# A change to a kernel

A Trainium2 kernel in raw Bass. Each change is traced through the code before it is run; then its result is given, and at the end why.

## The inputs

From the reference program:

~~~python
D_MODEL = 1024
BATCH = 1
SEQ = 128
DEPTH = 2
DEC_BATCH = 1
DEC_SEQ = 512
PAST_LEN = 128
GRID_W = 64
HEAD_DIM = 64
N_GROUPS = 4
GROUP_WIDTH = D_MODEL // N_GROUPS
N_HEADS = GROUP_WIDTH // HEAD_DIM
D_FF = ((8 * D_MODEL // 3 + 255) // 256) * 256
N_MOD = 9
GLA_RANK = 16
GLA_TAU = 16.0
CHUNK = 64
Q_BLOCK = 128
NA_KH = 8
NA_KW = 16
NA_QC = 16
NA_KCB = NA_QC + NA_KW
ROPE_BASE = 10000.0
EPS = 1e-6
SPLIT_SIZES = (GROUP_WIDTH,) * 4 + (2 * GLA_RANK,) + (GROUP_WIDTH,) * 3 + (GROUP_WIDTH,) * 4 + (2 * N_HEADS, 2 * N_HEADS) + (GROUP_WIDTH,) * 4
N_IN = sum(SPLIT_SIZES)
SPLIT_POINTS = tuple(int(s) for s in np.cumsum(SPLIT_SIZES)[:-1])
kernel_name = 'hybrid_diffusion_step'
~~~

The reference program's inputs, by name, type and shape:

~~~text
x_prompt: float32 [1, 128, 1024]
x_sample: float32 [1, 512, 1024]
cache_na_k: float32 [1, 2, 4, 128, 64]
cache_na_v: float32 [1, 2, 4, 128, 64]
state_gla: float32 [1, 2, 2, 4, 64, 64]
state_mlstm_C: float32 [1, 2, 2, 4, 64, 64]
state_mlstm_n: float32 [1, 2, 2, 4, 64]
state_mlstm_m: float32 [1, 2, 2, 4]
state_ret: float32 [1, 2, 2, 4, 64, 64]
c: float32 [1, 1024]
c_ctx: float32 [1024]
w_mod: float32 [2, 1024, 9216]
b_mod: float32 [2, 9216]
norm_w: float32 [2, 6, 1024]
ffn_w1: float32 [2, 2, 1024, 2816]
ffn_w3: float32 [2, 2, 1024, 2816]
ffn_w2: float32 [2, 2, 2816, 1024]
w_in: float32 [2, 1024, 3888]
w_out: float32 [2, 1024, 1024]
gla_w_a2: float32 [2, 2, 16, 256]
gla_b_a: float32 [2, 2, 256]
gla_norm_w: float32 [2, 64]
na_rpb: float32 [2, 4, 15, 31]
mlstm_b_i: float32 [2, 2, 4]
mlstm_b_f: float32 [2, 2, 4]
ret_decay: float32 [2, 2, 4]
ret_norm_w: float32 [2, 64]
~~~

## The kernel

This version passes the check below. Parts that the changes do not touch are left out, as marked.

~~~python
import concourse.bass as bass
from concourse import mybir
from contextlib import ExitStack
FP = mybir.dt.float32
FR = mybir.dt.float32r
ALU = mybir.AluOpType
ACT = mybir.ActivationFunctionType
AXX = mybir.AxisListType.X
P = 128
DM = 1024
KT = DM // P
SEQ, DEC = 128, 512
NTOK = SEQ + DEC
NT = NTOK // P
HALF = NTOK // 2
DEPTH = 2
FF = 2816
FT = FF // P
HD = 64
# ... lines 20 to 23 left out
GF_T = FT // 2
SLOTS = 2
SLOT_W = 2 * DM
PARTS = 4
# ... lines 28 to 33 left out
MOD_U = 3 * KT // 2
U_FFN = (MOD_U, 0, 0)
GRP_U = (GF_T + MOD_U + KT, 0, GF_T + KT)
U_GATES = U_FFN[0] + 2 * GRP_U[0]
# ... lines 38 to 42 left out
U_O2 = U_O1 + 4
U_FFN = (MOD_U, 0, U_O2 + 1)
# ... lines 45 to 59 stand in the diff
PRE = [[("pre", 2 * z + f, a) for f in range(2) for a in range(2)] for z in range(2)]
PIECES = []
# ... lines 62 to 70 left out
FILL = {(0, 0): (1, 1, 1, 1, 1, 1, 1), (0, 1): (5, 1, 1, 1, 1, 1, 1),
        (1, 0): (4, 1, 1, 1, 1, 0, 0), (1, 1): (0, 1, 1, 0, 1, 0, 0),
# ... lines 73 to 83 stand in the diff
for _name, _w in (("bmod", 9 * KT), ("normw", 6 * KT), ("ba", 4), ("gb", 1), ("m0", 1), ("rd", 12),
                  ("gnw", HD), ("rnw", HD), ("kc", 2 * P), ("vc", GW)):
    PARAMS[_name] = (_at, _w)
    _at += _w
PARAM_W = _at
class Signals:
    def __init__(self, new, l):
        self.loaded = [new(f"slot{i}_loaded{l}") for i in range(SLOTS)]
# ... lines 92 to 94 left out
        self.split_done = new(f"split_done{l}")
# ... lines 96 to 116 left out
        self.unit_done = new(f"unit_done{l}")
        self.unit_evac = new(f"unit_evac{l}")
        self.par_loaded = new(f"par_loaded{l}")
        self.mod_ready = new(f"mod_ready{l}")
# ... lines 121 to 123 left out
        self.rstd_ready = new(f"rstd_ready{l}")
# ... lines 125 to 149 left out
def build(nc, I, O):
    ctx = ExitStack()
    with ctx:
        def sb(name, words):
            return ctx.enter_context(nc.sbuf_tensor(name, [P, words], FP))
        x_flat = sb("xT", KT * NTOK)[:, :]
        xT = x_flat.rearrange("p (k n) -> p k n", k=KT)
        spill = nc.dram_tensor("spill", (P, KT, NTOK), FP, kind="Internal").ap()
        raw = sb("raw", SLOTS * SLOT_W)
        const = sb("const", CONST_W)
        par = sb("par", PARAM_W)
# ... lines 161 to 164 left out
        rstd = sb("rstd", NTOK)
        small = sb("small", 256)
        def split_sb(name, words):
# ... lines 168 to 174 stand in the diff
        arena = sb("arena", ARENA_W)
        a2 = nc.alloc_sbuf_tensor_at("hidden", [P, 2, GF_T * NTOK], FR, offset=arena_at)[:, :, :]\
            .rearrange("p s (k n) -> p s k n", k=GF_T)
        ps = ctx.enter_context(nc.psum_tensor("ps", [P, 8 * BANK], FP))
        def C(name, parts=P):
            a, w = CONSTS[name]
            return const[0:parts, a:a + w]
        def W(name, parts=P):
            a, w = PARAMS[name]
            return par[0:parts, a:a + w]
        def area(a, w):
            return arena[:, a:a + w]
        def tiles(ap, n):
            return ap.rearrange("p (t n) -> p t n", t=n)
        sqb = area(2 * GF_T * NTOK, NTOK)
        mrow = area(2 * GF_T * NTOK + NTOK, 256)
        yT = tiles(area(ARENA_W - KT * NTOK, KT * NTOK), KT)
# ... lines 192 to 221 left out
        qk2 = nc.alloc_sbuf_tensor_at("na_qk", [P, 2, 4 * NTOK], FR, offset=arena_at + 4 * 5144)[:, :, :]\
            .rearrange("p s (f n) -> p s f n", f=4)
        kc2 = nc.alloc_sbuf_tensor_at("na_kc", [P, 2, 2 * P], FR, offset=arena_at + 4 * 14456)[:, :, :]\
# ... lines 225 to 227 left out
        SB = [area(2560 + NTOK * i, NTOK) for i in (0, 1)]
        cat.append(tiles(area(3864, 1280), 2))
        PT = [tiles(area(14968, NTOK), NT), RQK[:, :, GW:GW + P]]
        rpb = area(10832, NH * 14 * HD)
        ident, ones = C("ident"), C("ones")
        causal = C("causal").rearrange("p (z i) -> p z i", z=2)
# ... lines 234 to 240 stand in the diff
        p_done = once("p_done")
        a_done = once("a_done")
        o_done = once("o_done")
        ot_done = once("ot_done")
        wl_done = once("wl_done")
        w_ready = once("w_ready")
        na_s = once("na_s")
        na_read = once("na_read")
        na_max = once("na_max")
        na_e = once("na_e")
        na_n = once("na_n")
        na_pt = once("na_pt")
        na_ptc = once("na_ptc")
        na_o = once("na_o")
        na_oc = once("na_oc")
        split_begun = once("split_begun")
        turn_begun = once("turn_begun")
        gate_pre = once("gate_pre")
        gate_sp = once("gate_sp")
        gate_log = once("gate_log")
        gate_exp = once("gate_exp")
        gate_t = once("gate_t")
        gate_cols = once("gate_cols")
        signals = [Signals(once, l) for l in range(DEPTH)]
        whole = lambda n: n if n <= U_GATES else n - N_PIECE_UNITS
        UD = lambda n: whole(n) + 1 + SLOTS
        EV = lambda n: whole(n) + 1 + 2
        BANK_OF = lambda p: (6 + p % 2) * BANK
# ... lines 269 to 275 stand in the diff
        R = lambda l, g, z, t: ((3 * l + g) * 2 + z) * NT + t + 1
        BLOCKS = lambda l, n: l * NT * NH + n
# ... lines 278 to 281 left out
        def acc(base):
            return ps[:, base:base + 2 * BANK].rearrange("p (a n) -> p a n", a=2)[:, :, 0:HALF]
# ... lines 284 to 295 stand in the diff
        with nc.Block() as block:
# ... lines 297 to 303 stand in the diff
                act.wait_ge(cond_loaded, 16)
                act.activation(cond, cond, ACT.Silu).then_inc(cond_ready, 1)
# ... lines 306 to 308 left out
                nc.vector.memset(ps[:, :], 0.0)
        with nc.Block() as block:
# ... lines 311 to 345 stand in the diff
                                if grp:
                                    load(n, SLOT_W, I["w_mod"][lm, m0])
                                    load(n + 1, SLOT_W, I["w13"][l, f0])
                                load(n + 2, SLOT_W, I["w_mod"][lm, m0 + 1])
                                with sp.Fori(0, GF_T - 1) as i:
                                    load(n + 3, SLOT_W, I["w13"][l, i + (f0 + 1)], i, ds=1)
                                    load(n + 4, SLOT_W, I["w_mod"][lm, i + (m0 + 2)], i)
                                n += GF_T + MOD_U
                            else:
                                with sp.Fori(0, GF_T // 2) as i:
                                    for u in range(2):
                                        load(n + u, SLOT_W, I["w13"][l, i * 2 + (f0 + u)], i)
# ... lines 358 to 366 stand in the diff
                            load(U_GATES, KT * 96, I["w_gates"][l])
                            for q in range(15):
                                load(U_C + q, SLOT_W, I["w_in"][l, q])
                            for q in range(4):
                                load(U_O1 + q, 6 * 256, I["w_out1"][l, q])
                            load(U_O2, SLOT_W, I["w_out2"][l])
            @block.gpsimd
# ... lines 374 to 383 stand in the diff
                            pool.wait_ge(sig.dense_done, AFTER[SPLIT[l][k - SLOTS]])
                        elif k >= SLOTS:
                            pool.wait_ge(sig.unit_done, i * du + UD(SPLIT[l][k - SLOTS]))
                        pool.sem_inc(split_begun, 1)
                        w, src = split_ap(l, n, words), slot_ap(l, n, words)
                        step = words // PARTS
                        for q in range(PARTS):
                            at = slice(q * step, (q + 1) * step)
                            nc.gpsimd.tensor_scalar(w[:, 0, at], src[:, at], 1.0, 1.0, ALU.mult, ALU.mult)\
                                .then_inc(sig.pool_hi, 1)
                        for q in range(PARTS):
                            at = slice(q * step, (q + 1) * step)
                            pool.wait_ge(sig.pool_hi, i * (2 * PARTS) + (k * PARTS + q + 1))
                            nc.gpsimd.tensor_tensor(w[:, 1, at], src[:, at], w[:, 0, at].bitcast(FP), ALU.subtract)\
                                .then_inc(sig.split_done, 1)
# ... lines 399 to 415 stand in the diff
                            split(U_GATES, KT * 96)
                            for q in range(15):
                                split(U_C + q, SLOT_W)
                            for q in range(4):
                                split(U_O1 + q, 6 * 256)
                            split(U_O2, SLOT_W)
            @block.tensor
            def _(pe):
                for l, sig in enumerate(signals):
                    mm = pe.matmul
                    pe.sem_inc(sig.unit_done, SLOTS + FIRST_U[l])
                    if l:
                        pe.sem_inc(sig.mtr_done, MOD_U)
                    def claim(n, i=0, du=2):
                        pe.wait_ge(sig.split_done, i * (2 * PARTS) + SD(l, n))
                        pe.wait_ge(sig.unit_evac, i * du + (whole(n) + 1))
                        return half(n)
                    def three_pass(out, w, x, first, last):
                        mm(out, w[0], x[0], start=first, stop=False)
# ... lines 435 to 441 stand in the diff
                            strip = slice(k % 4 * 32, k % 4 * 32 + 2)
                            last = mm(ps[strip, half(n):half(n) + 256], cond[:, k, :], w[:, k, :],
                                      start=k < 4, stop=k >= 4)
                        last.then_inc(sig.unit_done, 1)
                    def mod_turn(n, q, i=0):
                        pe.wait_ge(sig.mrow_ready, i + (q + 1))
                        pe.sem_inc(turn_begun, 1)
                        for m in range(2):
                            c = half(n) + BANK + 2 * m
                            last = mm(ps[:, c:c + 2], mrow[:, m * P:(m + 1) * P], C("pick"), start=True, stop=True)
                        last.then_inc(sig.mtr_done, 1)
                    def sums(v, n=None):
                        if n:
                            pe.wait_ge(sig.unit_evac, EV(n - 1))
                        if v % 2 == 0 and (v or l):
                            for k in range(KT):
                                pe.wait_ge(sig.sq_ready, KT * v + k + 1)
                                for a in range(2):
                                    last = mm(ps[:, (2 + a) * BANK:(2 + a) * BANK + HALF], ones, yT[:, k, a * HALF:(a + 1) * HALF],
                                              start=k == 0, stop=k == KT - 1)
                        else:
                            pe.wait_ge(sig.acc_add, KT * ((v + 1) // 2 + 1))
                            for a in range(2):
                                last = mm(ps[:, (2 + a) * BANK:(2 + a) * BANK + HALF], ones, rstd[:, a * HALF:(a + 1) * HALF],
                                          start=True, stop=True)
                        last.then_inc(sig.ss_done, 1)
                        if v or l:
                            pe.wait_ge(sig.rstd_ready, v + 1)
# ... lines 470 to 482 left out
                    def first_products(s, base, blocks):
# ... lines 484 to 491 left out
                        last.then_inc(sig.unit_done, 1)
                    def up_weights(n):
                        w = split_ap(l, n, SLOT_W).rearrange("p s (b k c) -> p s b k c", b=2, k=KT)
                        return w[:, :, 0], w[:, :, 1]
                    def up(n, i=0, du=2, between=None):
                        base = claim(n, i, du)
                        gate, value = up_weights(n)
                        feature_major(base, gate, h2)
                        if between:
                            between()
                        feature_major(base + 2 * BANK, value, h2).then_inc(sig.unit_done, 1)
                    def down(n, i=0, between=None, need=None):
                        base = claim(n, i)
                        w = split_ap(l, n, GF_T * P).rearrange("p s (f c) -> p s f c", f=GF_T)
# ... lines 506 to 514 stand in the diff
                            turn = (lambda: mod_turn(n, q)) if mods else None
                            if grp:
                                up(f, between=turn)
                            else:
                                first_products(s, claim(f), up_weights(f))
                                if turn:
                                    turn()
                            if mods:
                                mod(n + 2)
                                with pe.Fori(0, GF_T // 2) as i:
                                    for u in range(2):
                                        m = n + 2 + 2 * u
                                        up(m + 1, i, 4, lambda: mod_turn(m, q + 1 + u, i * 2))
                                        mod(m + 2, i, 4)
                                n += GF_T + MOD_U
                                turn = lambda: mod_turn(n - 1, q + GF_T)
                            else:
                                with pe.Fori(0, GF_T // 2) as i:
                                    for u in range(2):
                                        up(n + 1 + u, i)
                                n += GF_T
                                turn = None
# ... lines 537 to 545 stand in the diff
                        base = claim(U_GATES)
                        w = split_ap(l, U_GATES, KT * 96).rearrange("p s (k c) -> p s k c", k=KT)
                        first_products(1, base, (w,))
                    line = iter(range(len(PIECES)))
                    def dense(count):
                        for _ in range(count):
# ... lines 552 to 562 left out
                            pe.wait_ge(sig.split_done, SD(l, n))
# ... lines 564 to 646 left out
                    def concat(c):
                        pe.wait_ge(sig.fin_ready, c)
# ... lines 649 to 666 stand in the diff
                    ffn(0, 0)
                    sums(1, U_GATES)
                    sums(2, U_GATES)
# ... lines 670 to 680 left out
                    for z in range(2):
                        for f in range(2):
                            c = BANK + (z * 2 + f) * NT
                            for a in range(2):
                                row = z * NH + 2 * f + a
                                last = mm(ps[a * HD:(a + 1) * HD, c:c + NT],
                                          ident[0:8, row:row + 1].to_broadcast([8, HD]),
# ... lines 688 to 799 left out
                    pe.wait_ge(sig.split_done, SD(l, U_O2))
# ... lines 801 to 820 left out
            def _(act):
                for l, sig in enumerate(signals):
# ... lines 823 to 826 left out
                    def norm(v, n0):
                        for k in range(KT):
                            if v % 2 == 0:
                                if v:
                                    act.wait_ge(sig.x_ready, KT * (v // 2 - 1) + k + 1)
                                elif l:
                                    act.wait_ge(signals[l - 1].x_ready, 2 * KT + k + 1)
# ... lines 834 to 855 left out
                        fn(rstd[:, :], rstd[:, :], ACT.Exp, scale=-0.5).then_inc(sig.rstd_ready, 1)
                    def modulate(s):
                        for k in range(KT):
                            act.wait_ge(sig.hmul_ready, KT * s + k + 1)
                            for c, cols in enumerate((slice(0, SEQ), slice(SEQ, NTOK))):
                                last = fn(h2[:, 0, k, cols], yT[:, k, cols], ACT.Identity,
                                          bias=modS[:, 3 * KT * s + k, c:c + 1])
                            last.then_inc(sig.h_hi, 1)
                    def ffn(s, j):
                        def one(n, i2, f, count, per):
                            act.wait_ge(sig.a_lo, i2 * per + (count + 1))
                            act.wait_ge(sig.unit_done, i2 * 2 + UD(n))
# ... lines 868 to 870 left out
                        act.preload_act_table_set("silu_and_others")
                        if s:
# ... lines 873 to 879 stand in the diff
                                with act.Fori(0, GF_T) as i:
                                    one(n + 1, i, hi[:, bass.ds(i * NTOK, NTOK)], c, 1)
                            else:
                                with act.Fori(0, GF_T // 2) as i:
                                    for u in range(2):
                                        one(n + u, i, hi[:, bass.ds(i * (2 * NTOK) + u * NTOK, NTOK)], c + u, 2)
                                one(n + GF_T - 1, 0, a2[:, 0, GF_T - 1, :], c + GF_T - 1, 0)
                    tail = iter(range(len(PIECES)))
                    def drain(count):
                        for _ in range(count):
                            p = next(tail)
                            n, kind, i, j = PIECES[p]
                            act.wait_ge(sig.dense_done, p + 1)
                            cols = slice(j * HALF, (j + 1) * HALF)
                            src = ps[:, BANK_OF(p):BANK_OF(p) + (HALF if kind != "tok" else j * GW)]
                            if kind == "pre":
                                z, f = i // 2, i % 2
                                b = W("ba")[:, i:i + 1]
                                fn(tiles(KA[z], 2)[:, f, cols], src, ACT.Abs, bias=b)
                                last = fn(tiles(QA[z], 2)[:, f, cols], src, ACT.Identity, bias=b)
                            elif kind == "tok":
                                dst = {U_C + 2: None, U_C + 3: Oc, U_A: Va, U_A + 3: Ga, U_D: RQK[:, :, 0:GW],
                                       U_D + 1: RQK[:, :, GW:2 * GW], U_D + 2: Vd, U_D + 3: Gd, U_B + 2: Vn}[n]
                                if n == U_C + 2:
                                    last = fn(Vc[:, i:i + j, :, 0:HD],
                                              src.rearrange("p (t h e) -> p t h e", t=j, h=NH), ACT.Copy)
                                else:
                                    if len(dst.shape) == 2:
                                        dst = tiles(dst, NT)
                                    last = fn(dst[:, i:i + j, :], tiles(src, j), ACT.Copy,
                                              scale=QSCALE if n == U_D else 1.0)
                            elif n in (U_B, U_B + 1):
                                f = 2 * (n - U_B) + i
                                if n == U_B + 1 and j == 0:
                                    act.wait_ge(sig.qd_ready, 2)
                                    fn(knew[:, i, :], src[:, 0:P], ACT.Copy)
                                fn(qk2[:, 0, f, cols], src, ACT.Copy, scale=QSCALE if n == U_B else 1.0)\
                                    .then_inc(sig.dense_hi, 1)
                                continue
                            else:
                                dst = {U_C: FM[:, i, cols], U_C + 1: FM[:, 2 + i, cols], U_A + 1: FMa[:, i, cols],
                                       U_A + 2: FMa[:, 2 + i, cols]}.get(n)
                                if n >= U_O1:
                                    dst = yT[:, 2 * (n - U_O1) + i, cols]
                                last = fn(dst, src, ACT.Copy, scale=QSCALE if n in (U_C, U_A + 1) else 1.0)
                            last.then_inc(sig.dense_act, 1)
# ... lines 926 to 949 left out
                    def state_in(g, z):
# ... lines 951 to 953 left out
                        src = I["st_c"][l, z] if g == G_C else I["st_ad"][l, 0 if g == G_A else 1, z]
# ... lines 955 to 964 left out
                        fn(d, d, ACT.Exp, scale=1.0 / TAU).then_inc(sig.ae_ready, 1)
# ... lines 966 to 972 stand in the diff
                    norm(1, U_GATES - KT)
# ... lines 974 to 976 left out
                    act.dma_start(wa2[64:96, :], I["wa2"][l]).then_inc(sig.wa2_loaded, 16)
# ... lines 978 to 1071 left out
                    act.dma_start(rpb, I["rpb"][l]).then_inc(sig.rpb_loaded, 16)
# ... lines 1073 to 1108 left out
                    norm(5, U_ALL[l] - KT)
            @block.vector
            def _(dve):
                for l, sig in enumerate(signals):
                    V = nc.vector
                    dve.sem_inc(sig.unit_evac, 2 + FIRST_U[l])
                    if l:
                        dve.sem_inc(sig.mrow_ready, MOD_U)
                        dve.sem_inc(sig.acc_add, KT)
                    dve.sem_inc(sig.a_lo, 1)
                    V.memset(small[:, 0:255], 0.0)
# ... lines 1120 to 1126 stand in the diff
                        dve.wait_ge(sig.unit_done, i2 * 2 + UD(n))
                        V.tensor_copy(mrow, ps[:, half(n):half(n) + 256]).then_inc(sig.mrow_ready, 1)
                    def mod_cols(n, q, i1=0, m0=0):
                        dve.wait_ge(sig.mtr_done, i1 + (q + 1))
                        m = i1 * 2 + (2 * q - m0)
                        V.tensor_tensor(modS[:, bass.ds(m, 2), :], tiles(ps[:, half(n) + BANK:half(n) + BANK + 4], 2),
                                        par[:, bass.ds(m + PARAMS["bmod"][0], 2)]
                                        .unsqueeze(2).to_broadcast([P, 2, 2]), ALU.add).then_inc(sig.unit_evac, 1)
                    def mod_gates(s, sig):
                        m0 = 3 * KT * s
                        g = normw[:, 2 * s + 1, :].unsqueeze(2).to_broadcast([P, KT, 2])
                        V.scalar_tensor_tensor(gg_all[:, s], modS[:, m0 + 2 * KT:m0 + 3 * KT, :],
                                               1.0 if s == 1 else 0.5, g, ALU.mult, ALU.mult).then_inc(sig.gate_ready, 1)
                    def mod_scales(s, sig):
                        m0 = 3 * KT * s
                        g = normw[:, 2 * s, :].unsqueeze(2).to_broadcast([P, KT, 2])
                        V.scalar_tensor_tensor(gs_all[:, s], modS[:, m0 + KT:m0 + 2 * KT, :], 1.0, g,
                                               ALU.add, ALU.mult).then_inc(sig.mod_ready, 1)
# ... lines 1145 to 1153 left out
                    def norm_step(s, k):
                        parts = tuple(enumerate((slice(0, SEQ), slice(SEQ, NTOK))))
                        if k < KT:
                            for c, cols in parts:
                                last = V.scalar_tensor_tensor(yT[:, k, cols], xT[:, k, cols], gs_all[:, s, k, c:c + 1],
                                                              rstd[:, cols], ALU.mult, ALU.mult)
                            last.then_inc(sig.hmul_ready, 1)
                        if k:
                            m = k - 1
                            dve.wait_ge(sig.h_hi, KT * s + m + 1)
                            for c, cols in parts:
                                last = V.scalar_tensor_tensor(h2[:, 1, m, cols], yT[:, m, cols],
                                                              modS[:, 3 * KT * s + m, c:c + 1],
                                                              h2[:, 0, m, cols].bitcast(FP), ALU.add, ALU.subtract)
                            last.then_inc(sig.h_ready, 1)
                    def norm_in(s):
                        dve.wait_ge(sig.mod_ready, s + 1)
                        dve.wait_ge(sig.rstd_ready, 2 * s + 1)
                        for k in range(KT + 1):
                            norm_step(s, k)
                    def norm_out(s):
                        dve.wait_ge(sig.rstd_ready, 2 * s + 2)
                        for k in range(KT + 1):
                            if k < KT:
                                dve.wait_ge(sig.y_scaled, KT * s + k + 1)
                                V.tensor_tensor(yT[:, k, :], yT[:, k, :], rstd[:, :], ALU.mult).then_inc(sig.y_norm, 1)
                            if k:
                                dve.wait_ge(sig.y_norm, KT * s + k)
                                V.tensor_tensor(xT[:, k - 1, :], xT[:, k - 1, :], yT[:, k - 1, :], ALU.add)\
                                    .then_inc(sig.x_ready, 1)
                    def ffn(s, j):
                        lo, hi = (a2[:, p].rearrange("p k n -> p (k n)") for p in (1, 0))
                        def one(n, i2, at, count, per):
# ... lines 1187 to 1190 left out
                            V.tensor_tensor(lo[:, at], rstd[:, :], hi[:, at].bitcast(FP), ALU.subtract)\
                                .then_inc(sig.a_lo, 1)
                        def down(n, i2, dst, grp):
                            dve.wait_ge(sig.unit_done, i2 * 2 + UD(n))
                            dst = dst.rearrange("p (a n) -> p a n", a=2)
                            if grp == 0:
                                last = V.tensor_copy(dst, acc(half(n)))
                            else:
                                last = V.tensor_tensor(dst, dst, acc(half(n)), ALU.add)
# ... lines 1200 to 1209 stand in the diff
                                with dve.Fori(0, GF_T) as i:
                                    mod_cols(n, q, i, m0)
                                    one(n + 1, i, bass.ds(i * NTOK, NTOK), c, 1)
                                    mod_rows(n + 2, i)
                                mod_cols(n + 2 * GF_T, q + GF_T, 0, m0)
                                n += GF_T + MOD_U
                            else:
                                with dve.Fori(0, GF_T // 2) as i:
                                    for u in range(2):
# ... lines 1219 to 1232 stand in the diff
                    lower = iter([p for p in range(len(PIECES)) if BY_DVE[p]])
                    def lows(count):
                        for _ in range(count):
# ... lines 1236 to 1240 left out
                            V.scalar_tensor_tensor(qk2[:, 1, f, cols], ps[:, BANK_OF(p):BANK_OF(p) + HALF],
                                                   QSCALE if n == U_B else 1.0, qk2[:, 0, f, cols].bitcast(FP),
                                                   ALU.mult, ALU.subtract).then_inc(sig.dense_dve, 1)
                    def scan_group(g, z, bmask, decay, between=None):
# ... lines 1245 to 1358 left out
                        V.tensor_tensor(OTh, OTh, gate.rearrange("p (a e) -> p a e", e=HD), ALU.mult)\
                            .then_inc(sig.fin_ready, 1)
# ... lines 1361 to 1390 stand in the diff
                    dve.drain()
                    mod_scales(1, sig)
                    mod_scales(2, sig)
                    mod_gates(1, sig)
                    mod_gates(2, sig)
                    norm_out(0)
                    norm_in(1)
                    dve.wait_ge(sig.unit_done, UD(U_GATES))
# ... lines 1399 to 1410 left out
                    m0 = W("m0")
                    carry = C("carry")
# ... lines 1413 to 1493 left out
                    rope = C("rope").rearrange("p (t s e) -> p t s e", t=NT, s=2)
# ... lines 1495 to 1558 left out
                    def na_in(b):
# ... lines 1560 to 1569 left out
                        else:
                            m = (h * 14 + 6 - 2 * (t - 1)) * HD
                            V.tensor_tensor(s[:, 0:DEC], ps[:, c:c + DEC], rpb[:, m:m + DEC], ALU.add)
                            V.tensor_copy(s[:, DEC:NTOK], ps[:, d:d + P]).then_inc(na_read, 1)
# ... lines 1574 to 1603 left out
                            V.tensor_tensor(r3, r3, C("namask").unsqueeze(1).to_broadcast([P, 14 * NH, HD]), ALU.add)
# ... lines 1605 to 1623 left out
        with nc.Block() as block:
            @block.sync
            def _(sp):
                sp.dma_start(O["y"], xT).then_inc(y_out, 16)
                sp.wait_ge(y_out, 16)
def constants():
    import numpy as np
    c = np.zeros((P, CONST_W), np.float32)
    def put(name, a):
        at, w = CONSTS[name]
# ... lines 1634 to 1646 left out
    put("namask", np.tile(np.where((k >= lo) & (k < lo + WIN), 0.0, NEG), (2, 1)))
    j = i[:, None]
    causal = np.stack([i[None] >= j, i[None] <= j], 1)
# ... lines 1650 to 1659 left out
def lay_out(v):
# ... lines 1661 to 1677 left out
    at = np.concatenate([[0], np.cumsum(sizes)])
# ... lines 1679 to 1727 left out
def kernel(**inputs):
# ... lines 1729 to 1733 left out
    I = {k: nc.dram_tensor("in_" + k, a.shape, FP, kind="ExternalInput").ap() for k, a in arrays.items()}
# ... lines 1735 to 1749 left out
~~~

## The check

Each version is built for the chip and then run in the instruction-level simulator with its race detector on. The run must end, and the outputs must be finite and agree with the reference within bounds. A version can fail by a data race, a semaphore race, a deadlock, NaN or inf, wrong values, a read of memory that it has not written, or a refusal by the build. The simulator fills memory that was never written with NaN and refuses most reads of bytes that still belong to an earlier tile.

## Change 1, to the kernel above

~~~diff
--- before.py
+++ after.py
@@ -45,15 +45,29 @@
 U_ALL = [U_FFN[2] + 2 * GRP_U[2] + (MOD_U if _l + 1 < DEPTH else 0) for _l in range(DEPTH)]
 FIRST_U = [0] + [MOD_U] * (DEPTH - 1)
 N_PIECE_UNITS = U_O2 + 1 - U_C
+FIRST = KT
+EXTRA = MOD_U - FIRST
+def begins(l, s, grp):
+    if (l, s, grp) == (0, 0, 0):
+        return FIRST
+    return U_FFN[s] + grp * GRP_U[s]
+def mod_before(l, s, grp):
+    if s:
+        return 3 * MOD_U
+    return (FIRST if l == 0 else MOD_U) if grp == 0 else 2 * MOD_U
+def extras(l, s, grp):
+    return EXTRA if (l, s, grp) == (0, 0, 0) else 0
 def has_mods(l, s, grp):
     return s == 0 or (s == 2 and grp == 1 and l + 1 < DEPTH)
 SPLIT = []
 for _l in range(DEPTH):
-    _mods = set(range(MOD_U))
+    _mods = set(range(FIRST if _l == 0 else MOD_U))
     for _s in (0, 2):
         for _g in range(2):
             if has_mods(_l, _s, _g):
-                _mods |= {U_FFN[_s] + _g * GRP_U[_s] + 2 * _m for _m in range(MOD_U)}
+                _n = begins(_l, _s, _g)
+                _mods |= {_n + 2 * _m for _m in range(MOD_U)}
+                _mods |= {_n + GF_T + MOD_U + 1 + 2 * _m for _m in range(extras(_l, _s, _g))}
     SPLIT.append([n for n in range(U_ALL[_l]) if n not in _mods])
 FEAT = [("feat", m, a) for m in range(2) for a in range(2)]
 TOK = [("tok", 0, 2), ("tok", 2, 2), ("tok", 4, 1)]
@@ -73,11 +87,12 @@
         (2, 0): (0, 1, 1, 1, 1, 0, 0), (2, 1): (0, 1, 1, 1, 1, 0, 0)}
 CONSTS = {}
 _at = 0
-for _name, _w in (("ident", P), ("ones", P), ("rope", NT * 2 * HD), ("namask", HD), ("causal", 2 * P),
+for _name, _w in (("pick", 2), ("ones", P), ("ident", P), ("rope", NT * 2 * HD), ("namask", HD), ("causal", 2 * P),
                   ("anti", 2 * P), ("block", P), ("blockn", SW), ("diff", 2 * P), ("posrow", 2 * P),
-                  ("poscol", 2), ("carry", NTOK), ("pick", 2)):
+                  ("poscol", 2), ("carry", NTOK)):
     CONSTS[_name] = (_at, _w)
     _at += _w
+CONST_A = CONSTS["ident"][0]
 CONST_W = _at
 PARAMS = {}
 _at = 0
@@ -168,7 +183,7 @@
             return ctx.enter_context(nc.sbuf_tensor(name, [P, 2, words], FR))
         h2 = split_sb("h2", KT * NTOK)[:, :, :].rearrange("p s (k n) -> p s k n", k=KT)
         w_split = [split_sb("wsplit0", SLOT_W)]
-        first_raw = nc.alloc_sbuf_tensor_at("first_raw", [P, SLOTS * SLOT_W], FP, offset=-(-nc.sbuf_base // 32) * 32)
+        first_raw = nc.alloc_sbuf_tensor_at("first_raw", [P, FIRST * SLOT_W], FP, offset=-(-nc.sbuf_base // 32) * 32)
         w_split.append(split_sb("wsplit1", SLOT_W))
         ARENA_W = 20736
         arena_at = -(-nc.sbuf_base // 32) * 32
@@ -234,7 +249,8 @@
         anti = C("anti").rearrange("p (z i) -> p z i", z=2)
         once = lambda name: ctx.enter_context(nc.semaphore(name))
         cond_loaded, const_loaded, x_loaded = once("cond_loaded"), once("const_loaded"), once("x_loaded")
-        first_loaded = [once(f"first{i}_loaded") for i in range(SLOTS)]
+        sums_loaded = once("sums_loaded")
+        first_loaded = [once(f"first{i}_loaded") for i in range(FIRST // 2)]
         cond_ready, y_out = once("cond_ready"), once("y_out")
         u_done = once("u_done")
         t_done = once("t_done")
@@ -269,7 +285,8 @@
         N_DVE = [sum(BY_DVE[:p + 1]) for p in range(len(PIECES))]
         N_ACT = [p + 1 - N_DVE[p] for p in range(len(PIECES))]
         slot = lambda l, n: (n + l) % SLOTS
-        use = lambda n: 16 * ((n if n < MOD_U else n - MOD_U) // SLOTS + 1)
+        ring0 = lambda l: MOD_U if l else FIRST
+        use = lambda l, n: 32 if first(l, n) else 16 * ((n - ring0(l)) // SLOTS + 1)
         SD = lambda l, n: PARTS * (SPLIT[l].index(n) + 1)
         half = lambda n: (n % 2) * 4 * BANK
         G_C, G_A, G_D = 0, 1, 2
@@ -284,12 +301,12 @@
         def halves(ap):
             return ap.rearrange("p (a n) -> p a n", a=2)
         def first(l, n):
-            return l == 0 and n < MOD_U
+            return l == 0 and n < FIRST
         def slot_ap(l, n, words):
-            ring = first_raw if first(l, n) else raw
-            return ring[:, slot(l, n) * SLOT_W:slot(l, n) * SLOT_W + words]
+            ring, at = (first_raw, n) if first(l, n) else (raw, slot(l, n))
+            return ring[:, at * SLOT_W:at * SLOT_W + words]
         def arrival(l, n):
-            return (first_loaded if first(l, n) else signals[l].loaded)[slot(l, n)]
+            return first_loaded[n // 2] if first(l, n) else signals[l].loaded[slot(l, n)]
         def split_ap(l, n, words):
             at = SPLIT[l].index(n) + sum(len(SPLIT[i]) for i in range(l))
             return w_split[at % SLOTS][:, :, 0:words]
@@ -297,7 +314,16 @@
             @block.sync
             def _(sp):
                 sp.dma_start(cond, I["cond"]).then_inc(cond_loaded, 16)
-                sp.dma_start(const[:, :], I["const"]).then_inc(const_loaded, 16)
+                sp.dma_start(const[:, 0:CONST_A], I["const"][:, 0:CONST_A]).then_inc(sums_loaded, 16)
+                for n in range(FIRST):
+                    sp.dma_start(slot_ap(0, n, SLOT_W), I["w_mod"][0, n]).then_inc(arrival(0, n), 16)
+                    if n == 0:
+                        sp.dma_start(par[:, :], I["par"][0]).then_inc(signals[0].par_loaded, 16)
+                    if n == 3:
+                        sp.dma_start(slot_ap(0, FIRST + 1, SLOT_W), I["w13"][0, 0])\
+                            .then_inc(arrival(0, FIRST + 1), 16)
+                sp.dma_start(slot_ap(0, FIRST, SLOT_W), I["w_mod"][0, FIRST]).then_inc(arrival(0, FIRST), 16)
+                sp.dma_start(const[:, CONST_A:CONST_W], I["const"][:, CONST_A:CONST_W]).then_inc(const_loaded, 16)
             @block.scalar
             def _(act):
                 act.dma_start(xT, I["x"]).then_inc(x_loaded, 16)
@@ -311,35 +337,24 @@
             @block.sync
             def _(sp):
                 for l, sig in enumerate(signals):
-                    if l == 0:
-                        sp.dma_start(par[:, :], I["par"][l]).then_inc(sig.par_loaded, 16)
                     def load(n, words, src, i=0, du=2, ds=2):
-                        if MOD_U <= n < MOD_U + SLOTS:
-                            if l:
-                                prior = U_ALL[l - 1] - SLOTS + n - MOD_U
-                                sp.wait_ge(signals[l - 1].split_done, SD(l - 1, prior))
+                        if n < ring0(l) + SLOTS:
+                            prior = U_ALL[l - 1] - SLOTS + n - MOD_U
+                            sp.wait_ge(signals[l - 1].split_done, SD(l - 1, prior))
                         elif n - SLOTS in SPLIT[l]:
                             sp.wait_ge(sig.split_done, i * (ds * PARTS) + SD(l, n - SLOTS))
                         else:
                             sp.wait_ge(sig.unit_done, i * du + UD(n - SLOTS))
                         sp.dma_start(slot_ap(l, n, words), src).then_inc(arrival(l, n), 16)
-                    if l == 0:
-                        for u in range(2):
-                            load(u, SLOT_W, I["w_mod"][l, u])
-                        load(MOD_U + 1, SLOT_W, I["w13"][l, 0])
-                        with sp.Fori(0, MOD_U // 2 - 1) as i:
-                            for u in range(2):
-                                load(2 + u, SLOT_W, I["w_mod"][l, i * 2 + (2 + u)], i)
-                        load(MOD_U, SLOT_W, I["w_mod"][l, MOD_U])
-                    else:
+                    if l:
                         load(MOD_U, SLOT_W, I["w_mod"][l, MOD_U])
                         load(MOD_U + 1, SLOT_W, I["w13"][l, 0])
                     for s, j in ((0, 0), (2, 1)):
                         for grp in range(2):
-                            n = U_FFN[s] + grp * GRP_U[s]
+                            n = begins(l, s, grp)
                             f0 = j * FT + grp * GF_T
                             if has_mods(l, s, grp):
-                                lm, m0 = (l, MOD_U * (1 + grp)) if s == 0 else (l + 1, 0)
+                                lm, m0 = (l, mod_before(l, s, grp)) if s == 0 else (l + 1, 0)
                                 if s:
                                     sp.wait_ge(na_oc, PAIRS(l, NT * 2))
                                     sp.dma_start(par[:, :], I["par"][lm]).then_inc(signals[lm].par_loaded, 16)
@@ -358,9 +373,14 @@
                                 load(n + GF_T - 1, SLOT_W, I["w13"][l, f0 + GF_T - 1])
                                 n += GF_T
                             d0 = (2 * j + grp) * KT
+                            x = extras(l, s, grp)
+                            for u in range(x):
+                                load(n + 2 * u, GF_T * P, I["w2"][l, d0 + u])
+                                load(n + 2 * u + 1, SLOT_W, I["w_mod"][l, m0 + MOD_U + u])
+                            n, d0 = n + 2 * x, d0 + x
                             for u in range(2):
                                 load(n + u, GF_T * P, I["w2"][l, d0 + u])
-                            with sp.Fori(0, KT // 2 - 1) as i:
+                            with sp.Fori(0, (KT - x) // 2 - 1) as i:
                                 for u in range(2):
                                     load(n + 2 + u, GF_T * P, I["w2"][l, i * 2 + (d0 + 2 + u)], i)
                         if s == 0:
@@ -374,10 +394,10 @@
             def _(pool):
                 for l, sig in enumerate(signals):
                     def split(n, words, i=0, du=2):
-                        pool.wait_ge(arrival(l, n), i * (8 * du) + use(n))
+                        pool.wait_ge(arrival(l, n), i * (8 * du) + use(l, n))
                         k = SPLIT[l].index(n)
                         if l == 0 and k == 1:
-                            pool.wait_ge(sig.unit_done, UD(MOD_U - 1))
+                            pool.wait_ge(sig.unit_done, UD(FIRST - 1))
                         if l and k < SLOTS:
                             pool.wait_ge(signals[l - 1].unit_done, UD(SPLIT[l - 1][k - SLOTS]))
                         if k >= SLOTS and SPLIT[l][k - SLOTS] in AFTER:
@@ -399,17 +419,21 @@
                     for s in (0, 2):
                         for grp in range(2):
                             step = 2 if has_mods(l, s, grp) else 1
-                            n = U_FFN[s] + grp * GRP_U[s] + step - 1
+                            n = begins(l, s, grp) + step - 1
                             for u in range(2):
                                 split(n + u * step, SLOT_W)
                             with pool.Fori(0, (GF_T - 3) // 2) as i:
                                 for u in range(2):
                                     split(n + (2 + u) * step, SLOT_W, i, 2 * step)
                             split(n + (GF_T - 1) * step, SLOT_W)
-                            n = U_FFN[s] + grp * GRP_U[s] + GF_T + (MOD_U if step == 2 else 0)
+                            n = begins(l, s, grp) + GF_T + (MOD_U if step == 2 else 0)
+                            x = extras(l, s, grp)
+                            for u in range(x):
+                                split(n + 2 * u, GF_T * P)
+                            n += 2 * x
                             for u in range(2):
                                 split(n + u, GF_T * P)
-                            with pool.Fori(0, KT // 2 - 1) as i:
+                            with pool.Fori(0, (KT - x) // 2 - 1) as i:
                                 for u in range(2):
                                     split(n + 2 + u, GF_T * P, i)
                         if s == 0:
@@ -435,7 +459,7 @@
                         mm(out, w[0], x[1], start=False, stop=False)
                         return mm(out, w[1], x[0], start=False, stop=last)
                     def mod(n, i=0, du=2):
-                        pe.wait_ge(arrival(l, n), i * (8 * du) + use(n))
+                        pe.wait_ge(arrival(l, n), i * (8 * du) + use(l, n))
                         pe.wait_ge(sig.unit_evac, i * du + (whole(n) + 1))
                         w = tiles(slot_ap(l, n, SLOT_W), KT)
                         for k in range(KT):
@@ -506,9 +530,9 @@
                         feature_major(base, w, a2, between=between, need=need).then_inc(sig.unit_done, 1)
                     def ffn(s, j):
                         for grp in range(2):
-                            n = U_FFN[s] + grp * GRP_U[s]
+                            n = begins(l, s, grp)
                             mods = has_mods(l, s, grp)
-                            q = MOD_U * (1 + grp) if s == 0 else 3 * MOD_U
+                            q = mod_before(l, s, grp)
                             if mods and grp:
                                 mod(n)
                             f = n + mods
@@ -537,9 +561,15 @@
                             def hidden(k):
                                 if k in (0, GF_T - 1):
                                     pe.wait_ge(sig.a_lo, 1 + j * FT + grp * GF_T + (GF_T if k else GF_T - 1))
-                            down(n, between=turn, need=hidden)
+                            x = extras(l, s, grp)
+                            for u in range(x):
+                                down(n, between=turn, need=None if u else hidden)
+                                mod(n + 1)
+                                turn = lambda: mod_turn(n - 1, q + MOD_U + u)
+                                n += 2
+                            down(n, between=turn, need=None if x else hidden)
                             down(n + 1)
-                            with pe.Fori(0, KT // 2 - 1) as i:
+                            with pe.Fori(0, (KT - x) // 2 - 1) as i:
                                 for u in range(2):
                                     down(n + 2 + u, i)
                     def gates():
@@ -649,18 +679,15 @@
                         ten_turns(lambda i: OT[:, i % NT, i // NT * P:(i // NT + 1) * P], sig.cat_t, sig.cat_done, 3 * (c - 1))
                     if l == 0:
                         mod(0)
-                        mod(1)
+                        pe.wait_ge(sums_loaded, 16)
+                        for n in range(1, FIRST):
+                            mod(n)
+                            mod_turn(n - 1, n - 1)
+                            if n == FIRST - 2:
+                                sums(0)
+                        mod(FIRST)
+                        mod_turn(FIRST - 1, FIRST - 1)
                         pe.wait_ge(const_loaded, 16)
-                        mod_turn(0, 0)
-                        for a, b in ((0, 3), (3, MOD_U // 2 - 1)):
-                            with pe.Fori(0, b - a) as i:
-                                for u in range(2):
-                                    mod(2 * a + 2 + u, i)
-                                    mod_turn(2 * a + 1 + u, 2 * a + 1 + u, i * 2)
-                            if a == 0:
-                                sums(0)
-                        mod(U_FFN[0])
-                        mod_turn(MOD_U - 1, MOD_U - 1)
                     else:
                         mod(U_FFN[0])
                         sums(0)
@@ -873,7 +900,7 @@
                             act.wait_ge(sig.st_out, 6 * 16)
                             act.wait_ge(sig.m_out, 16)
                         for grp in range(2):
-                            n = U_FFN[s] + grp * GRP_U[s]
+                            n = begins(l, s, grp)
                             c = j * FT + grp * GF_T
                             hi = a2[:, 0].rearrange("p k n -> p (k n)")
                             if has_mods(l, s, grp):
@@ -966,7 +993,6 @@
                     eps = small[:, 255:256]
                     if l == 0:
                         act.wait_ge(x_loaded, 16)
-                        act.wait_ge(const_loaded, 16)
                     norm(0, 0)
                     modulate(0)
                     ffn(0, 0)
@@ -1120,7 +1146,6 @@
                     if l == 0:
                         V.memset(small[:, 255:256], EPS)
                     dve.wait_ge(sig.par_loaded, 16)
-                    dve.wait_ge(const_loaded, 16)
                     bmod = W("bmod")
                     normw = tiles(W("normw"), 6)
                     def mod_rows(n, i2):
@@ -1200,10 +1225,10 @@
                             last.then_inc(sig.unit_evac, 1)
                         y0 = ARENA_W - KT * NTOK
                         for grp in range(2):
-                            n = U_FFN[s] + grp * GRP_U[s]
+                            n = begins(l, s, grp)
                             c = j * FT + grp * GF_T
                             if has_mods(l, s, grp):
-                                q, m0 = (MOD_U * (1 + grp), 0) if s == 0 else (3 * MOD_U, 6 * MOD_U)
+                                q, m0 = mod_before(l, s, grp), 0 if s == 0 else 6 * MOD_U
                                 if s:
                                     dve.wait_ge(signals[l + 1].par_loaded, 16)
                                 mod_rows(n, 0)
@@ -1219,14 +1244,23 @@
                                         one(n + u, i, bass.ds(i * (2 * NTOK) + u * NTOK, NTOK), c + u, 2)
                                 one(n + GF_T - 1, 0, slice((GF_T - 1) * NTOK, GF_T * NTOK), c + GF_T - 1, 0)
                                 n += GF_T
+                            x = extras(l, s, grp)
+                            for u in range(x):
+                                down(n, 0, yT[:, u, :], grp)
+                                mod_rows(n + 1, 0)
+                                mod_cols(n + 1, q + MOD_U + u)
+                                n += 2
+                            if x:
+                                dve.drain()
+                                mod_gates(s, sig)
                             for u in range(2):
-                                down(n + u, 0, yT[:, u, :], grp)
+                                down(n + u, 0, yT[:, x + u, :], grp)
                             if grp:
                                 add_square(2 * s + 1, 0)
-                            with dve.Fori(0, KT // 2 - 1) as i:
+                            with dve.Fori(0, (KT - x) // 2 - 1) as i:
                                 for u in range(2):
-                                    down(n + 2 + u, i, arena[:, bass.ds(i * (2 * NTOK) + (y0 + (2 + u) * NTOK), NTOK)],
-                                         grp)
+                                    down(n + 2 + u, i,
+                                         arena[:, bass.ds(i * (2 * NTOK) + (y0 + (x + 2 + u) * NTOK), NTOK)], grp)
                                     if grp:
                                         add_square(2 * s + 1, 1 + u, i)
                         add_square(2 * s + 1, KT - 1)
@@ -1361,30 +1395,17 @@
                     Tq = area(11856, 1280).rearrange("p (a e) -> p a e", e=HD)
                     if l == 0:
                         mod_rows(0, 0)
-                        for a, b in ((0, 1), (1, 2), (2, 3)):
-                            with dve.Fori(0, b - a) as i:
-                                for u in range(2):
-                                    mod_cols(2 * a + u, 2 * a + u, i * 2)
-                                    mod_rows(2 * a + 1 + u, i)
-                            if a < 2:
-                                for k in range(a * KT // 2, (a + 1) * KT // 2):
+                        for n in range(FIRST):
+                            mod_cols(n, n)
+                            if n + 1 < FIRST:
+                                mod_rows(n + 1, 0)
+                            if n in (2, 4):
+                                for k in range((n - 2) * KT // 4, n * KT // 4):
                                     add_square(0, k)
-                        for n in range(6, 8):
-                            mod_cols(n, n)
-                            mod_rows(n + 1, 0)
                         dve.drain()
                         mod_scales(0, sig)
-                        dve.wait_ge(sig.mod_ready, 1)
-                        dve.wait_ge(sig.rstd_ready, 1)
-                        for n in range(8, MOD_U):
-                            for k in (2 * n - 16, 2 * n - 15):
-                                norm_step(0, k)
-                            mod_cols(n, n)
-                            if n + 1 < MOD_U:
-                                mod_rows(n + 1, 0)
-                        norm_step(0, KT)
-                        dve.drain()
-                        mod_gates(0, sig)
+                        norm_in(0)
+                        dve.wait_ge(const_loaded, 16)
                     else:
                         norm_in(0)
                     ffn(0, 0)
~~~

### Trace

1. Hunks in order.
   - Tables: `FIRST` = 8, `EXTRA` = 4; new `begins`, `mod_before`, `extras`; `SPLIT` is recomputed.
   - `CONSTS` reordered: `pick`, `ones`, then `ident`; `CONST_A` = 130.
   - `first_raw` grows from 2 to 8 slots (64 KiB).
   - `sums_loaded` is new; `first_loaded` becomes four semaphores.
   - `use`, `first`, `slot_ap`, `arrival` are rewritten.
   - First block: the sync queue issues units 0..9, `par` and both constant parts.
   - Sync loop: early loads go; extra `w2`/`w_mod` pairs come.
   - Pool: `use(l, n)`, the guard `UD(FIRST - 1)`, extra splits.
   - Tensor: `mod_before`, the extras loop in `ffn`, an unrolled opening.
   - Scalar: `begins`; the `const_loaded` wait is removed.
   - Vector: the `const_loaded` wait moves; extras loop; unrolled opening with `norm_in(0)`.

2. Unit numbers, layer 0, group 0. `MOD_U` = 12 and `GF_T` = 11. `begins` = 8, so the modulation units are 8, 10, .., 30 and the up units 9, .., 29. Extras start at 8 + 23 = 31: downs 31, 33, 35, 37 and mods 32, 34, 36, 38. Then downs 39..42 follow. Group 1 begins at 12 + 31 = 43, which meets it exactly. `SPLIT` removes 8 + 11 + 12 + 1 + 2m = 32 + 2m, matching. Modulation indices are 0..7, 8..19, 20..23, then 24..35: complete.

3. Does the enlarged `first_raw` overwrite live data? It starts where `wsplit1` starts and covers 16384 words: 4096 of `wsplit1` and arena words up to about 12288. `sqb` starts at 14080, `mrow` at 14720, `yT` at 15616, so those stay clear. `a2` occupies words 0..14079, and its first write by Scalar waits on `unit_done` at `UD(9)`, which PE reaches after mods 0..7. `wsplit1` is first written at k = 1, behind `UD(7)` = 10: the initial 2 plus 8 mods. Both overlaps are ordered.

4. Arrivals. Units 0 and 1 share `first_loaded[0]`, and each consumer waits for 32, the full sum of both. The Trainium skill's DMA page warns that a partial count on a shared semaphore proves nothing; the full total is sound. Unit 8 uses `loaded[0]` at 16 and unit 9 uses `loaded[1]` at 16. Unit 10 gets 16*(2//2+1) = 32, and its load waits for `UD(8)`. The ring is consistent.

5. Constants. PE reads `pick` and `ones` only after `pe.wait_ge(sums_loaded, 16)`. Scalar lost its own wait, but its `ffn` waits on `unit_done` from units issued after PE's `const_loaded` wait. Scalar's lines inside `norm` are partly left out, so whether they read a constant cannot be seen; the printed ones do not. Vector waits before `ffn(0, 0)`.

6. The opening handshake by hand. PE: mod 0, then for n = 1: mod 1, turn 0. Mod n needs `unit_evac` >= n+1; it starts at 2, so columns 0..n-2 suffice. Vector: rows 0, cols 0, rows 1, and so on. At n = 6, PE runs mod 6 (evac 7, cols 0..4 done), turn 5 (rows 5 done), then `sums(0)` needing `acc_add` = 8. Vector adds squares 0..3 after rows 3 and 4..7 after rows 5, before `mod_cols(5)`. That closes. Last trip: mod 7, turn 6, then mod 8 and turn 7. Vector has issued rows 7 and goes on to cols 7, scales and `norm_in(0)`. The 8 mods fill 16 columns of `modS`, which are the shift and scale columns read there. No hang here.

7. Counts on entering the extras. `mrow_ready`: 8 from the opening, 1 for unit 8, 11 from `mod_rows(n + 2, i)`, giving 20. `mtr_done` on PE: turns for q = 0..18 are done, that is 19, with q = 19 pending in `turn = lambda: mod_turn(n - 1, q + GF_T)`.

8. Extras on PE, u = 0. n = 31 and q = 8. `down(31, between=turn)` calls `mod_turn(30, 19)`, which waits for `mrow_ready` >= 20: met. `mtr_done` becomes 20. Then `mod(32)`, and `turn = lambda: mod_turn(n - 1, q + MOD_U + u)` is created; n becomes 33.

9. Which u does that lambda use? It closes over `ffn`'s local names and reads them when called. The call happens in the next trip's `down`, where u is already 1. The first argument is designed for this: n - 1 = 32 is right. The count is not: q + MOD_U + u = 8 + 12 + 1 = 21, where modulation 20 needs 20. So `pe.wait_ge(sig.mrow_ready, i + (q + 1))` becomes a wait for 22.

10. Can `mrow_ready` reach 22? Vector at u = 0 runs `down(31, ..)`, `mod_rows(32, 0)` making `mrow_ready` 21, then `mod_cols(32, 20)`. That waits for `mtr_done` >= 21. PE has raised it to 20, and the 21st increment belongs to the turn that is waiting for 22. `mod_rows(34, 0)`, which would supply 22, stands behind that `mod_cols` in Vector's program. `mrow_ready` is otherwise raised in advance only when `l` is nonzero, and on layer 1's own semaphore. The two engines wait on each other for ever.

11. Could another binding save it? `mod_turn` has `i=0`, so nothing is subtracted. The final lambda, called after the loop with u = 3, would ask for 23 and be right, but the loop does not get that far. The older lambdas inside `Fori` bodies are called in the same trip, so their u is current; only the extras carry one across trips.

12. Remaining places. The Vector loop calls `mod_cols(n + 1, q + MOD_U + u)` directly with the right u. PSUM in the extras: downs are in banks 4 and 5, mods in bank 0, turns in bank 1, so there is no new collision. The sync code covers four extra pairs and the Pool code their four downs; both then cover two downs and (8 - 4)//2 - 1 = 1 trip of two downs, which gives 39..42. These are consistent.

13. Weighing. The overlaps, arrival counts and opening close. The late-bound u makes PE wait for `mrow_ready` = 22 while Vector waits for `mtr_done` = 21, on every schedule, early in layer 0. The forecast is a deadlock between Tensor and Vector in the first group's down units.

Verdict before the run: it deadlocks (chance of passing: 3 in 100).

### Result

The version deadlocked.

~~~text
DeadlockException: Deadlock detected!
simulate(): machine quiescent with 16 timeline(s) still parked — deadlock:
  core 0 I-140: parked on SemWait { wait: SyncWait { sync_type: semaphore, id: 162, ant_name: Some("unit_done0"), wait_mode: sem_ge_imm, wait_value: Some(37), wait_reg: None }, receive_overhead_ns: 0 }
  core 0 I-15496: parked on SemWait { wait: SyncWait { sync_type: semaphore, id: 162, ant_name: Some("unit_done0"), wait_mode: sem_ge_reg, wait_value: None, wait_reg: Some("Activation_tmp_15493") }, receive_overhead_ns: 8 }
  core 0 I-17304: parked on SemWait { wait: SyncWait { sync_type: semaphore, id: 142, ant_name: Some("mtr_done0"), wait_mode: sem_ge_imm, wait_value: Some(21), wait_reg: None }, receive_overhead_ns: 7 }
[cut]
~~~

## Trying a fix

Steps 9 and 10 found it: `mtr_done0` at 21 is Vector's `mod_cols(32, 20)`, starved by the late-bound `u`. `unit_done0` at 37 is `UD(34)`, the sync queue's wait before loading unit 36. The rest is cut. The lambda must keep its own trip's `u`.

~~~diff
--- before.py
+++ after.py
@@ -566,5 +566,5 @@
                                 down(n, between=turn, need=None if u else hidden)
                                 mod(n + 1)
-                                turn = lambda: mod_turn(n - 1, q + MOD_U + u)
+                                turn = lambda u=u: mod_turn(n - 1, q + MOD_U + u)
                                 n += 2
                             down(n, between=turn, need=None if x else hidden)
~~~

The turns for units 32, 34, 36 and 38 now wait for `mrow_ready` 21 to 24, each supplied by Vector before its matching `mod_cols`. `n` stays late-bound, as `n - 1` needs. The callback still takes no argument, and group 1 starts from 24 turns. Counts and space are unchanged. The remaining risk is a race or wrong value after the extras that the deadlock hid; the printed counts show none, so a pass is likely. Chance of passing: 88 in 100.

The patched version passed the check.

The run confirms that with `u=u` the extras, the second group and layer 1 run to the end with outputs in bounds, in the simulator and not on a chip. The patch cures the fault: the turn for unit 32 now waits for its own row copy. It adds no wait and gives up no part of the change. The printed lines show no other lambda that carries a loop variable into a later trip.

## Why change 1 failed

The rule is Python's late binding of closure names, applied to the code's counts. Before the change the down units had no modulation units among them, and the one turn carried into them, `lambda: mod_turn(n - 1, q + GF_T)`, used no loop variable. A chip would hang too, since the increment that each wait needs stands behind the other wait in program order; the hang page of the Trainium skill lists unsatisfiable semaphore waits as a cause. Not run on a chip.

The trace in hindsight. Steps 8 to 10 decided it, and they hold. The recount agrees: 8 opening turns, 1 in the first up unit, 10 in the loop, then turn 19 in `down(31)`. Step 5 left open whether the hidden lines of Scalar's `norm` read a late constant, and step 12 took the banks of `feature_major` from `half` and `acc`. The patched version keeps those lines and passes, so in the simulator neither doubt leads to a failure; the chip is not run.

To carry over. When a loop unrolled in Python stores a lambda that is called in a later trip or after the loop, evaluate each captured name at the moment of the call. Check every index and address that follows from it, and compare each resulting wait value with the increments the other engines can make before they block.
